# A change to a kernel

A Trainium2 kernel in raw Bass. Each change is traced through the code before it is run; then its result is given, and at the end why.

## The inputs

From the reference program:

~~~python
D_MODEL = 1024
BATCH = 1
SEQ = 512
DEPTH = 1
CTX_LEN = 256
GRID_W = 64
ROPE_BASE = 10000.0
NORM_EPS = 1e-6
DA_HEADS = 4
DA_QK_DIM = 64
DA_V_DIM = 2 * DA_QK_DIM
DA_WIDTH = DA_HEADS * DA_V_DIM
Q_BLOCK = 128
GLA_HEADS = 4
GLA_K_DIM = 64
GLA_V_DIM = 128
GLA_WIDTH = GLA_HEADS * GLA_V_DIM
GLA_GATE_RANK = 16
GLA_GATE_TAU = 16.0
GLA_CHUNK = 64
MIX_WIDTH = DA_WIDTH + GLA_WIDTH
IN_PROJ_SIZES = (DA_HEADS * 2 * DA_QK_DIM, DA_HEADS * 2 * DA_QK_DIM, DA_WIDTH,
                 GLA_HEADS * GLA_K_DIM, GLA_HEADS * GLA_K_DIM, GLA_WIDTH, GLA_WIDTH,
                 GLA_GATE_RANK, GLA_GATE_RANK)
IN_PROJ_DIM = sum(IN_PROJ_SIZES)
N_GROUPS = 4
EXPERTS_PER_GROUP = 8
N_EXPERTS = N_GROUPS * EXPERTS_PER_GROUP
TOP_K = 2
EXPERT_HIDDEN = 512
DISPATCH_BLOCK = 128
DEPTH_2 = 2
N_BRANCHES = 3
NA_HEADS = 8
NA_HEAD_DIM = 64
NA_WIDTH = NA_HEADS * NA_HEAD_DIM
NA_WIN_H = 8
NA_WIN_W = 16
GM_GROUPS = 4
GM_CHUNK = 128
GM_GROUP_DIM = 128
MLA_HEADS = 8
MLA_Q_RANK = 256
def setup_inputs(seed=0):
    out = dict(first_inputs(seed))
    for name, value in second_inputs(seed + 1).items():
        if name != "x":
            out[name + "_2"] = value
    return out
def setup_inputs(seed=0):
    import zlib
    import numpy as np
    out = dict(_drawn_inputs(seed))
    spreads = {}
    factors = {'norm_mix_g': 7.044,
     'norm_ffn_g': 3.747,
     'da_lambda': 8.0,
     'da_subln_g': 8.0,
     'gla_gate_b': 5.829,
     'gla_norm_g': 8.0,
     'router_group_b': 8.0,
     'router_expert_b': 7.042,
     'final_norm_g': 2.71,
     'ctx_2': 3.259,
     'g_norm1_2': 8.0,
     'g_norm2_2': 4.594,
     'na_q_gain_2': 8.0,
     'na_k_gain_2': 8.0,
     'na_rpb_2': 34.104,
     'gm_ln_g_2': 8.0,
     'gm_ln_b_2': 8.0,
     'gm_b_s_2': 8.0,
     'mla_cq_gain_2': 8.0,
     'mla_ckv_gain_2': 8.0,
     'mla_q_gain_2': 8.0,
     'mla_k_gain_2': 8.0}
    for name, (base, spread) in spreads.items():
        noise = np.random.default_rng([zlib.crc32(name.encode()), seed]).standard_normal(out[name].shape)
        drawn = base * np.exp(spread * noise) if base else spread * noise
        out[name] = jnp.asarray(drawn.astype(out[name].dtype))
    for name, factor in factors.items():
        out[name] = (out[name] * factor).astype(out[name].dtype)
    return out
~~~

## The kernel

This version passes the check below. Parts that the changes do not touch are left out, as marked.

~~~python
import math
from contextlib import ExitStack
import numpy as np
import concourse.bass as bass
from concourse import mybir
F32 = mybir.dt.float32
F32R = mybir.dt.float32r
I32 = mybir.dt.int32
U32 = mybir.dt.uint32
ALU = mybir.AluOpType
ACT = mybir.ActivationFunctionType
AX = mybir.AxisListType.X
P = 128
D = 1024
KT = D // P
TL, TC = 4, 2
TA = TL + TC
# ... lines 18 to 29 left out
C_ID, C_TF, C_TB, C_BLK, C_US, C_CH = 0, 128, 256, 384, 512, 640
# ... lines 31 to 66 left out
class Plan:
    def __init__(self, n, owners):
        self.mm0, self.own, self.val = n["mm"], owners, []
        for o in owners:
            if o != "-":
                n[o] += 1
            self.val.append(n.get(o, 0))
        n["mm"] += len(owners)
    def done(self, i):
        return self.mm0 + i + 1
def program(nc, I, out):
    ctx = ExitStack()
    with ctx:
        at = {}
        def sb(name, shape, dt=F32):
            t = ctx.enter_context(nc.sbuf_tensor(name, shape, dt))
            at[name] = nc.sbuf_base - 4 * shape[-1] * (shape[1] if len(shape) > 2 else 1)
# ... lines 84 to 86 left out
        def sem(name):
            return ctx.enter_context(nc.semaphore(name))
        ring = sb("ring", [P, 2 * HALF])
        xl = sb("xl", [P, TA, D])
        hT = sb("hT", [P, KT * NTOK])
# ... lines 92 to 95 left out
        ps = ctx.enter_context(nc.psum_tensor("ps", [P, 8 * BANK], F32))
        hT_hi, hT_lo = over("hT_hi", "hT", 0, 6144), over("hT_lo", "pj", 12288, 6144)
        h1_hi, h1_lo = over("h1_hi", "pj", 6144, 6144), over("h1_lo", "xl", 0, 6144)
        w_hi, w_lo = over("w_hi", "Z", 0, 4096), over("w_lo", "Z", 4096, 4096)
        hm_lo = over("hm_lo", "xl", 0, 6144)
# ... lines 101 to 104 left out
        hTk = hT[:, :].rearrange("p (k n) -> p k n", k=KT)
        pjt = pj[:, :].rearrange("p (t n) -> p t n", t=TA)
        def bank(b, n=BANK):
            return ps[:, b * BANK:b * BANK + n]
        def C(at, n=P):
            return cst[:, at:at + n]
        ident = C(C_ID)
        cols = small[:, 0:R_ALL]
        modc = small[:, 252:540].rearrange("p (l n) -> p l n", l=3)
        Ac = small[:, 540:636].rearrange("p (l w n k) -> p l w n k", l=3, w=2, n=2)
        st = small[:, 640:1240]
        xspill = nc.dram_tensor("xspill", (P, TA * D), F32, kind="Internal").ap()
        modp = nc.dram_tensor("modp", (3, 2, 6 * D), F32, kind="Internal").ap()
        modd = nc.dram_tensor("modd", (3, 2, 6 * D), F32, kind="Internal").ap()
        hTd = nc.dram_tensor("hTd", (P, KT * NTOK), F32, kind="Internal").ap()
        xnd = nc.dram_tensor("xnd", (TL * P, D), F32, kind="Internal").ap()
        ybuf = nc.dram_tensor("ybuf", (NBLK * CAP, D), F32, kind="Internal").ap()
        al_lo, zo_hi, pj_r = over("al_lo", "Z", 0, 6144), over("zo_hi", "Z", 4096, 2048), over("pj_r", "pj", 0, TA * PW)
# ... lines 123 to 129 stand in the diff
        EV = {"a": evac_a, "v": evac_v}
        slot_in = [sem("slot0_in"), sem("slot1_in")]
        params_in, cols_in, mod_st = sem("params_in"), sem("cols_in"), sem("mod_st")
# ... lines 133 to 139 stand in the diff
        proj_in = [sem("proj_slot0_in"), sem("proj_slot1_in")]
        x_out, x_back = sem("x_out"), sem("x_back")
        yhi_ok, ylo_ok = sem("yhi_ok"), sem("ylo_ok")
        mring_in = [sem(f"merge_slot{i}_in") for i in range(4)]
        r_ok, k_sq, kq_ok = sem("r_ok"), sem("k_sq"), sem("kq_ok")
        modq_in, modq_T = sem("modq_in"), sem("modq_T")
        mod_done, mod_out, modT_done, modc_ok = sem("mod_done"), sem("mod_out"), sem("modT_done"), sem("modc_ok")
        modb_ok, modd_in, cols_done, cols_ok = sem("modb_ok"), sem("modd_in"), sem("cols_done"), sem("cols_ok")
        x_in = sem("x_in")
        silu_c = sem("silu_c")
        sumsq, var, std, xn_ok = sem("sumsq"), sem("var"), sem("std"), sem("xn_ok")
# ... lines 151 to 169 left out
        def tally():
            return {k: 0 for k in ("mm", "a", "v", "fence", "chunk", "ss", "var", "std", "xn", "at", "a2v", "v2a", "v2p", "prm")}
# ... lines 172 to 201 left out
        def load_mod(eng, c):
# ... lines 203 to 205 left out
            slot, ready, _ = mod_slot(c)
# ... lines 207 to 262 left out
        def act_mod_turn(act):
            act.wait_ge(modT_done, 2)
            act.activation(modr[0:96, :], bank(6, 3 * P)[0:96, :], ACT.Copy).then_inc(modb_ok, 1)
# ... lines 266 to 268 left out
        def sp_first(sp):
            sp.dma_start(cst[:, :], I["cst"]).then_inc(params_in, 16)
            sp.dma_start(xl[:, 0:TL, :], I["x"][0].rearrange("(t p) d -> p t d", p=P)).then_inc(x_in, 16)
            sp.dma_start(xl[:, TL:TA, :], I["ctx"][0].rearrange("(t p) d -> p t d", p=P)).then_inc(x_in, 16)
            for c in range(EARLY):
                load_mod(sp, c)
        def pe_first(pe):
# ... lines 276 to 285 left out
            nc.tensor.transpose(bank(5, 32), modq, ident[0:32, 0:32]).then_inc(modq_T, 1)
        def act_first(act, n):
            act.wait_ge(cols_done, 1)
            act.activation(cols, bank(0, R_ALL), ACT.Copy).then_inc(cols_ok, 1)
# ... lines 290 to 294 left out
        def dve_first(dve, n):
            dve_stats(dve, n, TA)
            for t in range(TA):
                nc.vector.tensor_scalar(XE(t), xl[:, t, :], st[:, 32 + t:33 + t], None, ALU.mult).then_inc(xn_ok, 1)
# ... lines 299 to 330 left out
        xn = [Z[:, D:2 * D], Z[:, 2 * D:3 * D]]
        def plan_norm(n, nt):
            return Plan(n, "av" * nt)
        def pe_norm(pe, n, nt, keep=None, each=None):
            p = plan_norm(n, nt)
            for t in range(nt):
                pe.wait_ge(xn_ok, n["xn"] + t + 1)
# ... lines 338 to 350 left out
        XE = lambda t: Z[:, D * t:D * t + D]
# ... lines 352 to 360 left out
        def act_norm(act, n, nt, l, m, early=False):
# ... lines 362 to 365 left out
            for t in range(nt):
                i = 2 * t
                act.wait_ge(mm_done, p.done(i))
                for k in range(4):
                    last = act.activation(hTk[:, k, 128 * t:128 * t + 128], bank(i % 4)[:, 128 * k:128 * k + 128], ACT.Identity,
                                          scale=Ac[:, l, t // TL, m, k:k + 1],
                                          bias=modc[:, l, 48 * (t // TL) + 24 * m + k:48 * (t // TL) + 24 * m + k + 1])
# ... lines 373 to 381 left out
        def dve_norm(dve, n, nt, l, m, keep=None, early=False):
# ... lines 383 to 385 left out
            for t in range(nt + 1):
                if t < nt and not early:
# ... lines 388 to 390 left out
                    nc.vector.tensor_scalar(dst, xl[:, t, :], st[:, 32 + t:33 + t], None, ALU.mult).then_inc(xn_ok, 1)
                if t >= 1:
# ... lines 393 to 395 left out
                    for k in range(4):
                        kk = 4 + k
# ... lines 398 to 438 left out
        ALLT, LAT = tuple(range(TA)), tuple(range(TL))
# ... lines 440 to 445 left out
        N1T = lambda i: pj[:, 512 * i:512 * i + 512]
# ... lines 447 to 461 left out
        def sp_lin1(sp, n, rel):
            p = plan_lin1(n)
            for x in range(N1 + 1):
# ... lines 465 to 470 left out
                c0, c1, _ = BL1[x // 2]
# ... lines 472 to 491 left out
        def pe_lin1(pe, n):
# ... lines 493 to 513 left out
            for g, (c0, c1) in enumerate(((0, 512), (512, 768))):
                i = 32 + g
                pe.wait_ge(EV[p.own[i - 6]], p.val[i - 6])
                for k in range(KT):
                    last = three(bank(i % 6, c1 - c0)[0:32, :], w1_hi[:, 32 * k:32 * k + 32], w1_lo[:, 32 * k:32 * k + 32],
                                 hhk[:, k, c0:c1], hmk[:, k, c0:c1], k == 0, k == KT - 1)
                last.then_inc(mm_done, 1)
        ROPE_AT = (4, 5, 6, 8)
        def act_lin1(act, n, p):
            q = 0
            act_lambda(act, n)
            for x in range(N1):
                j, half = x // 2, x % 2
                for m, t in enumerate(BL1[j][2]):
# ... lines 528 to 536 left out
            act.activation(lrt[0][0:32, :], bank(32 % 6)[0:32, :], ACT.Copy).then_inc(evac_a, 1)
        def dve_lin1(dve, n, p):
# ... lines 539 to 541 left out
            for x in range(N1):
                j, half = x // 2, x % 2
                if x in ROPE_AT:
# ... lines 545 to 548 left out
                    for i, c in enumerate((DQ, DK)):
                        dve_rope(dve, t, hv(c, 8, 64)(t), 8, 16, C_R1C, C_R1S, pjt[:, 2 * i, GR:GR + 512], pjt[:, 2 * i + 1, GR:GR + 512])
                    dve.drain()
                for m, t in enumerate(BL1[j][2]):
# ... lines 553 to 555 left out
                        dve_put(*BL1[j][:2], t, bank(i % 6)).then_inc(evac_v, 1)
                    q += 1
                    if q % 8 == 0:
                        dve_mod(dve, q // 8)
                dve_split1(dve, x + 2)
            dve.wait_ge(mm_done, p.done(33))
            nc.vector.tensor_copy(lrt[1][0:32, :], bank(33 % 6, 256)[0:32, :]).then_inc(evac_v, 1)
            for r in lrt:
                nc.vector.memset(r[32:33, :], 1.0)
# ... lines 565 to 620 stand in the diff
            return nc.vector.tensor_copy(pjt[:, t, c0:c1], b)
        kT = [Z[:, 0:768], Z[:, 768:1536]]
        qT = [Z[:, 1536:2304], Z[:, 2304:3072]]
        qz = [[Z[:, 1536:2304], Z[:, 2304:3072]], [hT[:, 4608:5376], hT[:, 5376:6144]]]
        EB = [[Z[:, 3072 + 1536 * u + 768 * m:3840 + 1536 * u + 768 * m] for m in range(2)] for u in range(2)]
        ET = [Z[:, 6144:6912], Z[:, 6912:7680]]
        class Attn:
            def __init__(self, n, heads, units):
                self.heads, self.units = heads, units
                self.nm = 2 if units[0]["combine"] else 1
                self.split = units[0]["rows"][0] == (0, 64)
                self.depth = 2 if self.nm == 2 else 4
                self.preps = [(h, side, ts) for h, (_, _, qts, _) in enumerate(heads) for side in ("k", "q")
                              for ts in ((0, 1, 2, 3), (4, 5)) if side == "k" or set(ts) <= set(qts)]
                first = {}
                for i, u in enumerate(units):
# ... lines 637 to 639 left out
                for j, (h, _, _) in enumerate(self.preps):
                    k = seen[h] = seen.get(h, -1) + 1
                    self.at.setdefault(-1 if h == 0 else first[h - 1] + k, []).append(j)
                c = lambda key, k=1: n.__setitem__(key, n.get(key, 0) + k) or n[key]
                self.s, self.e, self.mx, self.free, self.t, self.et, self.a, self.o, self.y = ([] for _ in range(9))
                for u in units:
                    for _ in range(self.nm):
# ... lines 647 to 649 left out
                        self.free.append((s_free_v, c("sf")) if u["bias"] is not None else (e_ok, n["e"]))
# ... lines 651 to 662 left out
        def pe_attn(pe, n, heads, units):
            A = Attn(n, heads, units)
            def prep(j):
                h, side, ts = A.preps[j]
                rows_, src, _, _ = heads[h]
# ... lines 668 to 691 left out
            def transp(i):
# ... lines 693 to 697 left out
                E = A.E(i, 0)
# ... lines 699 to 732 left out
        def prep_out(eng, A, j, who):
# ... lines 734 to 736 left out
            rows_, _, _, gain = A.heads[h]
# ... lines 738 to 754 left out
        def act_attn(act, n, heads, units):
            A = Attn(n, heads, units)
            def exps(i):
                u = units[i]
                k0 = 128 * u["keys"][0]
                for m in range(A.nm):
# ... lines 761 to 764 left out
                    E = A.E(i, m)[:, k0:768]
# ... lines 766 to 768 left out
            def et(i):
# ... lines 770 to 774 left out
                act.activation(ET[i % 2][:, 0:512], bank(4), ACT.Copy).then_inc(et_a, 1)
# ... lines 776 to 784 left out
        def dve_attn(dve, n, heads, units, lam=None, tables=None):
            A = Attn(n, heads, units)
            def maxima(i):
                u = units[i]
                k0 = 128 * u["keys"][0]
                for m in range(A.nm):
# ... lines 791 to 793 left out
                    if u["bias"] is not None:
                        if i >= A.depth:
                            dve.wait_ge(t_done, A.t[i - A.depth][1])
                        E = A.E(i, m)
                        dve.wait_ge(tb_ok, tables + u["head"] + 1)
                        u["bias"](E, ps[:, 1024 * (g % 2):1024 * (g % 2) + 768]).then_inc(s_free_v, 1)
# ... lines 800 to 803 left out
                    nc.vector.tensor_scalar(stat(i, m), stat(i, 6 + m), -1.0 if u["bias"] is not None else -u["scale"],
                                            None, ALU.mult).then_inc(mx_ok, 1)
            def norms(i):
# ... lines 807 to 810 left out
                if u["combine"]:
# ... lines 812 to 815 left out
                    nc.vector.scalar_tensor_tensor(E0, E0, stat(i, 4), E1, ALU.mult, ALU.subtract).then_inc(a_ok, 1)
# ... lines 817 to 847 left out
        def da_spec():
            def src(h):
                return lambda side, t: pjt[:, t, (DK if side == "k" else DQ) + 128 * h:(DK if side == "k" else DQ) + 128 * h + 128]
            heads = [(P, src(h), LAT, None) for h in range(4)]
            units = [dict(head=h, rows=((0, 64), (64, 128)), qt=t, keys=ALLT, bias=None, scale=64 ** -0.5, combine=True,
# ... lines 853 to 869 left out
        def rms_heads(eng, who, n, tiles, view, H, dh, gain, mul=1.0, at=0):
# ... lines 871 to 940 left out
        def act_gates(act, n):
# ... lines 942 to 950 left out
            for b in range(2):
                act.activation(sp_[:, 3 * b:3 * b + 3, :], sp_[:, 3 * b:3 * b + 3, :], ACT.Ln, bias=1.0).then_inc(a2v, 1)
# ... lines 953 to 1004 left out
        def act_dec(act, n):
            p = plan_dec(n)
            for (kind, t, j), i in DECO.items():
# ... lines 1008 to 1011 left out
                if kind == "t":
                    act.activation(kiT[:, t, :], bank(5), ACT.Copy).then_inc(evac_a, 1)
                elif j == 0:
# ... lines 1015 to 1017 left out
                    act.activation(ex[t % 2][1], bank((2 * t) % 4), ACT.Exp, scale=-1 / 16).then_inc(evac_a, 1)
                else:
                    act.activation(ex[t % 2][2], bank((2 * t + 1) % 4), ACT.Exp, scale=1 / 16).then_inc(evac_a, 1)
            act.wait_ge(mm_done, p.done(len(DECO)))
            act.activation(dec, bank(6, 48), ACT.Exp, scale=1 / 16).then_inc(evac_a, 1)
# ... lines 1023 to 1055 left out
        def act_states(act, n):
            p = plan_st(n)
            for i, ci in enumerate(ORD):
                act.wait_ge(mm_done, p.done(i))
                act.activation(Z[:, 512 * ci:512 * ci + 512], bank(i % 8), ACT.Copy).then_inc(evac_a, 1)
# ... lines 1061 to 1145 left out
        def act_glao(act, n):
            p = plan_o(n)
            for t in range(TL):
                for par in range(2):
                    act.wait_ge(mm_done, p.done(6 * t + 5))
                    act.activation(pjt[:, t, DK:DK + 512].rearrange("p (q a n) -> p a q n", q=2, a=2)[:, par],
                                   bank(4 + 2 * (t % 2) + par, 256).rearrange("p (q n) -> p q n", q=2), ACT.Copy).then_inc(evac_a, 1)
# ... lines 1153 to 1168 left out
        def each_turn(eng, n, who, nk, tiles, dst):
            p = plan_turn(n, nk, tiles)
            i = 0
            for t in tiles:
                for k0 in range(0, nk, 4):
                    if p.own[i] == who:
                        eng.wait_ge(mm_done, p.done(i))
                        b = bank(i % 8).rearrange("p (k n) -> p k n", k=4)
                        if who == "a":
                            nc.scalar.activation(dst(k0, t), b, ACT.Copy).then_inc(evac_a, 1)
# ... lines 1179 to 1203 left out
        def act_turn3(act, n, nt, q):
            p = plan_turn3(n, nt)
            for i in range(2 * nt):
                t, h = i // 2, i % 2
                act.wait_ge(mm_done, p.done(i))
                act.activation(hhk[:, 4 * h:4 * h + 4, P * t:P * t + P], bank(i % 8).rearrange("p (k n) -> p k n", k=4), ACT.Copy).then_inc(turn_hi, 1)
            act_out(act, q, 0)
        def dve_turn3(dve, n, nt, q):
            p = plan_turn3(n, nt)
            for i in range(2 * nt):
                t, h = i // 2, i % 2
                dve.wait_ge(turn_hi, p.g0 + i + 1)
                nc.vector.tensor_tensor(al(nt)[:, 4 * h:4 * h + 4, P * t:P * t + P], bank(i % 8).rearrange("p (k n) -> p k n", k=4),
                                        hhk[:, 4 * h:4 * h + 4, P * t:P * t + P], ALU.subtract).then_inc(evac_v, 1)
# ... lines 1218 to 1226 left out
        def sp_out(sp, n, rel, w, blocks, q, f0=None):
# ... lines 1228 to 1231 left out
            for x in range(4):
                if x == 3:
                    if f0 is not None:
                        sp.wait_ge(stage_done, f0 + 4 * 8)
                        sp.dma_start(xl[:, :, :].rearrange("p t d -> p (t d)"), xspill).then_inc(x_back, 16)
# ... lines 1237 to 1241 left out
        def act_out(act, q, x, p=None, nt=None):
# ... lines 1243 to 1245 left out
            act.activation(out_hi(q, x), W1[x % 3].rearrange("p (k n) -> p k n", n=512), ACT.Copy).then_inc(wo_hi_ok, 1)
        def dve_out(dve, q, x):
            dve.wait_ge(wo_hi_ok, 4 * q + x + 1)
            nc.vector.tensor_tensor(out_lo(x), W1[x % 3].rearrange("p (k n) -> p k n", n=512), out_hi(q, x), ALU.subtract).then_inc(wo_lo_ok, 1)
        def pe_out(pe, n, blocks, q):
            p, nt = plan_lin(n, blocks), len(blocks[0][2])
            for x in range(4):
                nb, kh = x // 2, x % 2
                pe.wait_ge(wo_lo_ok, 4 * q + x + 1)
                for t in blocks[0][2]:
# ... lines 1256 to 1258 left out
                    for k in range(4):
                        kk = 4 * kh + k
# ... lines 1261 to 1270 left out
        def dve_resid(dve, n, blocks, q, back):
            p, nt = plan_lin(n, blocks), len(blocks[0][2])
            tmp = [Z[:, 7168:7680], Z[:, 7680:8192]]
            n["gate"] = n.get("gate", 0) + 32
            dve_out(dve, q, 1)
            for nb, (c0, c1, ts, *_) in enumerate(blocks):
# ... lines 1277 to 1280 left out
                for t in ts:
                    i = nt * nb + t
                    dve.wait_ge(mm_done, p.done(i))
                    nc.vector.tensor_tensor(tmp[i % 2], bank(i % 8), gtb[:, t // TL, c0:c1], ALU.mult).then_inc(evac_v, 1)
# ... lines 1285 to 1536 left out
        def act_moe(act):
            nit = trips(act)
            with act.Fori(0, nit) as i:
                act.wait_ge(xt_done, 2 * i + 3)
                for k in range(4):
                    last = act.activation(xgT[:, k, :], bank(0)[:, 128 * k:128 * k + 128], ACT.Identity,
                                          scale=fA[:, k:k + 1], bias=fsh[:, k:k + 1])
# ... lines 1544 to 1662 left out
        def sp_proj(sp, n, l, rel, f0):
            R = Proj(n, l)
# ... lines 1665 to 1678 left out
        def proj_width(l, R, x):
            j, k0, k1, _ = R.pieces[x]
# ... lines 1681 to 1689 left out
        def pool_proj(pool, n, l):
            R = Proj(n, l)
# ... lines 1692 to 1701 left out
        def pe_proj(pe, n, l):
            R = Proj(n, l)
            for x, (j, k0, k1, g0) in enumerate(R.pieces):
                c0, c1, ts, _ = BL2[l][j]
# ... lines 1706 to 1734 left out
        def act_project(act, n, l):
            R = Proj(n, l)
# ... lines 1737 to 1819 left out
        def na_spec(l):
            return dict(tq=TQ[l], rows=[slice(0, 64), slice(64, 128)], tiled=True, scale=64 ** -0.5, E=EBN, ET=ETN,
# ... lines 1822 to 1825 left out
                        bias=lambda p, x, t: tbt[p][:, 896 * x + 64 * (6 - 2 * t):896 * x + 64 * (6 - 2 * t) + 512],
                        v=lambda p, x, kt: pjt[:, kt, NV + 128 * p + 64 * x:NV + 128 * p + 64 * x + 64],
                        y=lambda p, t: pjt[:, t:t + 2, NQ + P * p:NQ + P * p + P])
        def mla_spec(l):
            return dict(tq=TQ[l], rows=[slice(0, 96), slice(0, 96)], tiled=False, scale=96 ** -0.5, E=EBM, ET=ETM,
# ... lines 1831 to 1836 left out
                        bias=None,
                        v=lambda p, x, kt: pjt[:, kt, 128 * (2 * p + x) + 64:128 * (2 * p + x) + 128],
                        y=lambda p, t: pjt[:, t:t + 2, GMV + P * p:GMV + P * p + P])
        class Pairs:
# ... lines 1841 to 1893 left out
            def weights(self, u, x):
                E = self.S["E"][u % len(self.S["E"])][x]
# ... lines 1896 to 1902 left out
            def target(self, ci):
# ... lines 1904 to 1910 left out
                _, u, j = c
# ... lines 1912 to 1916 left out
        def pe_pairs(pe, n, S):
# ... lines 1918 to 1947 left out
            def chunk(ci):
# ... lines 1949 to 1951 left out
                if c[0] == "P":
                    _, b, _ = A.target(ci)
# ... lines 1954 to 1956 left out
                        last = nc.tensor.transpose(b[:, P * i:P * i + P], S["src"](c[1], c[2], t, *c[4:]), ident)
                else:
                    _, u, j = c
# ... lines 1960 to 1994 left out
        def chunk_out(eng, A, ci, who):
# ... lines 1996 to 2000 left out
            if who == "a":
                nc.scalar.activation(dst, src, ACT.Copy, **({} if gain is None else {"scale": gain})).then_inc(et_a, 1)
# ... lines 2003 to 2006 left out
        def act_pairs(act, n, S):
            A = Pairs(n, S)
            def exps(u, x):
                act.wait_ge(mx_ok, A.mx0 + 2 * u + (2 if S["tiled"] else x + 1))
                E, bias = A.weights(u, x), stat2(u, 0, x)
                if u >= len(S["E"]):
                    act.wait_ge(t_done, A.t0 + A.last[u - len(S["E"])] + 1)
                if A.ups[u][1] >= TL:
                    act.activation(E, A.ctx(u, x), ACT.Exp, bias=bias, scale=S["scale"], accum_out=stat2(u, 1, x)).then_inc(e_ok, 1)
                elif S["tiled"]:
                    act.activation(E[:, 512:768], A.ctx(u, x), ACT.Exp, bias=bias, scale=S["scale"], accum_out=stat2(u, 2, x))
                    act.activation(E[:, 0:512], E[:, 0:512], ACT.Exp, bias=bias, scale=S["scale"], accum_out=stat2(u, 1, x)).then_inc(e_ok, 1)
                else:
                    act.activation(E, A.region(u, x), ACT.Exp, bias=bias, scale=S["scale"], accum_out=stat2(u, 1, x)).then_inc(e_ok, 1)
            for i, cs in enumerate(A.steps):
# ... lines 2022 to 2030 left out
                if A.vs[i] and A.vs[i][-1][1] == 5:
                    g = A.vs[i][-1][0]
                    act.wait_ge(o_done, A.o0 + g + 1)
                    act.activation(S["y"](*A.ups[2 * g]), bank(6 + g % 2, 256).rearrange("p (k n) -> p k n", k=2), ACT.Copy).then_inc(y_ok, 1)
        def dve_pairs(dve, n, S, tables=None):
            A = Pairs(n, S)
            def maxima(u, x):
# ... lines 2038 to 2049 left out
                    nc.vector.tensor_tensor_reduce(A.weights(u, x)[:, 0:512], A.lat(u, x), S["bias"](p, x, t), 1.0, stat2(u, 5, x),
                                                   ALU.add, ALU.max, stat2(u, 6, x))
# ... lines 2052 to 2054 left out
                nc.vector.tensor_scalar(stat2(u, 0, x), stat2(u, 6, x), -S["scale"], None, ALU.mult).then_inc(mx_ok, 1)
# ... lines 2056 to 2084 left out
        def pool_pairs(pool, n, S, l):
# ... lines 2086 to 2090 left out
            for u in range(A.U):
                pool.wait_ge(r_ok, A.r0 + u + 1)
                for x in range(2):
                    E = A.weights(u, x)
# ... lines 2095 to 2119 left out
        def act_gm(act, n, l):
            p = plan_gm(n, l)
            act.wait_ge(mm_done, p.done(0))
            act.activation(wsT, bank(7), ACT.Copy).then_inc(evac_a, 1)
# ... lines 2124 to 2293 left out
        def merge_round(act, p, l, j, y):
# ... lines 2295 to 2300 left out
            act.activation(wm_hi[:, 2048 * y:2048 * y + 2048], mring[x % 4], ACT.Copy).then_inc(wr_ok, 1)
        def pool_merge(pool, n, l):
            merge_counts(n, l)
            for x in range(1, 18):
                n["wr"] += 1
                pool.wait_ge(wr_ok, n["wr"])
                pool.tensor_tensor(mr_lo[:, 2048 * (x % 4):2048 * (x % 4) + 2048], mring[x % 4], wm_hi[:, 2048 * (x % 3):2048 * (x % 3) + 2048],
                                   ALU.subtract).then_inc(w_lo_ok, 1)
        def pe_merge(pe, n, l):
            p = merge_counts(n, l)
            nt = len(TQ[l])
            def half(j, y, b, t):
                for k in range(4):
                    kk = 4 * y + k
# ... lines 2315 to 2344 left out
        def act_merge(act, n, l):
            p = merge_counts(n, l)
            nt = len(TQ[l])
            def yhi(u):
# ... lines 2349 to 2352 left out
                act.activation(YMH[u % 2], YB4(u // nt % 3, u % nt), ACT.Copy).then_inc(yhi_ok, 1)
# ... lines 2354 to 2356 left out
            act.activation(hT_hi[:, 0:3072], hT[:, 0:3072], ACT.Copy).then_inc(hh_back[0], 1)
# ... lines 2358 to 2374 left out
        def dve_merge(dve, n, l):
            p = merge_counts(n, l)
            nt = len(TQ[l])
            def ylo(u):
# ... lines 2379 to 2381 left out
                nc.vector.tensor_tensor(YML[u % 2], YB4(u // nt % 3, u % nt), YMH[u % 2], ALU.subtract).then_inc(ylo_ok, 1)
# ... lines 2383 to 2398 left out
                if b:
                    dve.drain()
                    nc.vector.tensor_tensor(a, a, mtmp[u % 2], ALU.add)
        hhk = hT_hi[:, :].rearrange("p (k n) -> p k n", k=KT)
        hlk = hT_lo[:, :].rearrange("p (k n) -> p k n", k=KT)
        hmk = hm_lo[:, :].rearrange("p (k n) -> p k n", k=KT)
        XM = lambda t: pj[:, D * t:D * t + D]
        NTMP = lambda i: Z[:, 512 * i:512 * i + 512]
# ... lines 2407 to 2430 stand in the diff
            act.dma_start(xspill[:, 0:nt * D], xl[:, 0:nt, :].rearrange("p t d -> p (t d)")).then_inc(x_out, 16)
            for t in range(nt // 2):
                act.activation(JUNK[0], xl[:, t, :], ACT.Square, accum_out=st[:, t:t + 1])
                act.drain()
            act.activation(st[:, 16:16 + nt // 2], st[:, 0:nt // 2], ACT.Copy).then_inc(sumsq, 1)
# ... lines 2436 to 2461 stand in the diff
                V.tensor_tensor_reduce(JUNK[1 + t - na], xl[:, t, :], xl[:, t, :], 1.0, st[:, 40:41], ALU.mult, ALU.add, st[:, 16 + t:17 + t])
            dve.drain()
            n["ss"] += 1
            dve.wait_ge(sumsq, n["ss"])
            V.tensor_scalar(st[:, 8:8 + nt], st[:, 16:16 + nt], 1.0 / D, EPS, ALU.mult, ALU.add).then_inc(var, 1)
            n["std"] += 1
# ... lines 2468 to 2507 stand in the diff
        yacc = pj[:, 0:6144].rearrange("p (t n) -> p t n", t=TA)
        rl = [Z[:, 8192:8704], Z[:, 8704:9216]]
        sqr = [Z[:, 9216:9728], Z[:, 9728:10240]]
        FH = D * 4 // 512
        class Ffn:
            def __init__(self, n, l):
                self.base = {k: n.get(k, 0) for k in ("fr", "fo", "fh", "fp")}
                spans = ((0, 512), (512, 768))[:2 if len(TQ[l]) > TL else 1]
                steps = [("h", 0)] + [x for hb in range(1, FH) for x in (("h", hb), ("y", hb - 1))] + [("y", FH - 1)]
                i, h, self.pieces, self.hcount, self.kind = 0, 0, [], [], []
                self.h_end = {}
                for kind, hb in steps:
                    for half in range(2):
                        gs = []
                        for what in ([(2 * half + m, c) for m in range(2) for c in spans] if kind == "h" else list(TQ[l])):
                            gs.append((i, what))
                            h += kind == "h"
                            self.hcount.append(h)
                            self.kind.append(kind)
                            i += 1
                        self.pieces.append((kind, hb, half, gs))
                    if kind == "h":
# ... lines 2530 to 2534 left out
        def sp_ffn(sp, n, rel, l):
            F = Ffn(n, l)
            for x, (kind, hb, half, _) in enumerate(F.pieces):
# ... lines 2538 to 2543 left out
                if kind == "h":
# ... lines 2545 to 2550 left out
        def pe_ffn(pe, n, l):
            F = Ffn(n, l)
            for x, (kind, hb, half, groups) in enumerate(F.pieces):
                if x:
                    pe.wait_ge(w_lo_ok, F.base["fp"] + x)
                if kind == "y":
                    pe.wait_ge(h1_lo_ok, F.base["fh"] + F.h_end[hb])
                for i, what in groups:
                    if i >= 8:
                        if F.kind[i - 8] == "h":
                            pe.wait_ge(h1_read, F.base["fr"] + F.hcount[i - 8])
                        else:
                            pe.wait_ge(out_read, F.base["fo"] + i - 7 - F.hcount[i - 8])
# ... lines 2564 to 2581 left out
        def act_ffn(act, n, l):
            F = Ffn(n, l)
            def split(x):
# ... lines 2585 to 2589 left out
                act.activation(WHI[x % 2], raw[x % 4], ACT.Copy).then_inc(w_hi_ok, 1)
# ... lines 2591 to 2594 left out
            for x, (kind, hb, half, groups) in enumerate(F.pieces):
                if kind == "h":
                    for i, (m, (c0, c1)) in groups:
                        act.wait_ge(mm_done, F.plan.done(i))
                        u = F.hcount[i] - 1
                        if u >= 2:
                            act.wait_ge(h1_lo_ok, F.base["fh"] + u - 1)
                        r = rl[u % 2][:, 0:c1 - c0]
                        act.activation(r, bank(i % 8, c1 - c0), ACT.Relu).then_inc(h1_read, 1)
                        act.drain()
                        act.activation(H1[hb % 2][0][:, m, c0:c1], r, ACT.Square).then_inc(h1_hi_ok, 1)
                split(x + 2)
                if kind == "h" and hb == FH - 1 and half == 1:
# ... lines 2608 to 2610 left out
                    act.wait_ge(h1_lo_ok, n["fh"])
                    load_gate(act, l + 1, 5)
        def dve_ffn(dve, n, l):
            F = Ffn(n, l)
            seen = F.base["fh"]
            def split(x):
# ... lines 2617 to 2619 left out
                nc.vector.tensor_tensor(WLO[x % 2], raw[x % 4], WHI[x % 2], ALU.subtract).then_inc(w_lo_ok, 1)
# ... lines 2621 to 2623 left out
            for x, (kind, hb, half, groups) in enumerate(F.pieces):
                for i, what in groups:
                    if kind == "h":
# ... lines 2627 to 2629 left out
                        dve.wait_ge(h1_read, F.base["fr"] + u + 1)
# ... lines 2631 to 2633 left out
                        dve.wait_ge(h1_hi_ok, seen)
                        nc.vector.tensor_tensor(H1[hb % 2][1][:, m, c0:c1], q, H1[hb % 2][0][:, m, c0:c1], ALU.subtract).then_inc(h1_lo_ok, 1)
                    else:
                        dve.wait_ge(mm_done, F.plan.done(i))
                        y = yacc[:, what, 512 * half:512 * half + 512]
                        if hb == 0:
                            nc.vector.tensor_copy(y, bank(i % 8)).then_inc(out_read, 1)
                        else:
                            nc.vector.tensor_tensor(y, y, bank(i % 8), ALU.add).then_inc(out_read, 1)
# ... lines 2643 to 2800 left out
        def _(sp):
# ... lines 2802 to 2806 left out
            sp.dma_start(xl[:, 0:TL, :], I["x"][0].rearrange("(t p) d -> p t d", p=P)).then_inc(x_again, 16)
# ... lines 2808 to 2813 left out
            sp.dma_start(xl[:, TL:TA, :], I["ctx_2"][0].rearrange("(t p) d -> p t d", p=P)).then_inc(x_in, 16)
# ... lines 2815 to 2820 left out
            for t in range(TL):
                sp.wait_ge(xn_ok, TA + t + 1)
# ... lines 2823 to 2838 left out
        def _(pool):
# ... lines 2840 to 2883 left out
        def _(pe):
# ... lines 2885 to 2914 left out
        def _(act):
# ... lines 2916 to 2954 left out
        def _(dve):
# ... lines 2956 to 3010 left out
~~~

## The check

Each version is built for the chip and then run in the instruction-level simulator with its race detector on. The run must end, and the outputs must be finite and agree with the reference within bounds. A version can fail by a data race, a semaphore race, a deadlock, NaN or inf, wrong values, a read of memory that it has not written, or a refusal by the build. The simulator fills memory that was never written with NaN and refuses most reads of bytes that still belong to an earlier tile.

## Change 1, to the kernel above

~~~diff
--- before.py
+++ after.py
@@ -123,7 +123,7 @@
         stage_done = sem("stage_done")
         wo_in, wo_hi_ok, wo_lo_ok, wo_half, turn_hi = [sem(f"wo_slot{i}_in") for i in range(3)], sem("wo_hi_ok"), sem("wo_lo_ok"), sem("wo_half"), sem("turn_hi")
         w1_in, w1_hi_ok, w1_lo_ok, w1_half = [sem(f"w1_slot{i}_in") for i in range(3)], sem("w1_hi_ok"), sem("w1_lo_ok"), sem("w1_half")
-        t1_a, t1_v, hi1_a, hi1_v = sem("t1_a"), sem("t1_v"), sem("hi1_a"), sem("hi1_v")
+        t1_a, hi1_a, hi1_v = sem("t1_a"), sem("hi1_a"), sem("hi1_v")
         grg_ok, fin_ok = sem("grg_ok"), sem("fin_ok")
         w2z, x_again = sem("w2z"), sem("x_again")
         mm_done, evac_a, evac_v = sem("mm_done"), sem("evac_a"), sem("evac_v")
@@ -133,7 +133,7 @@
         modr_in, mod_in = [sem(f"modr{l}_in") for l in range(3)], [sem(f"mod_slot{i}_in") for i in range(6)]
         raw_in, w_hi_ok, w_lo_ok = [sem(f"raw_slot{i}_in") for i in range(4)], sem("w_hi_ok"), sem("w_lo_ok")
         hh_ok, ht_tmp, h1_read, out_read, h1_hi_ok, h1_lo_ok = (sem(x) for x in ("hh_ok", "ht_tmp", "h1_read", "out_read", "h1_hi_ok", "h1_lo_ok"))
-        rstd_ok, xn_p, ht_tmp_v, hh_v = sem("rstd_ok"), sem("xn_p"), sem("ht_tmp_v"), sem("hh_v")
+        rstd_ok, xn_p, xn_a, hh_v = sem("rstd_ok"), sem("xn_p"), sem("xn_a"), sem("hh_v")
         half_used, hh_back = sem("half_used"), [sem("hh_back_a"), sem("hh_back_v")]
         wr_ok = sem("wr_ok")
         first_hi_ok, first_lo_ok = sem("first_piece_hi_ok"), sem("first_piece_lo_ok")
@@ -565,56 +565,78 @@
             dve_lambda(dve, n)
         def plan_norm1(n):
             return Plan(n, "-" * (2 * TA))
+        def units_of(nt):
+            return [("x", k) for k in range(KT)] + [("c", k) for k in range(0, KT, 2) if nt > TL]
+        def by_act(i):
+            return i % 3 == 2
+        def low_by_dve(i, nu):
+            return i in ((5, 8, 10, 11) if nu == 12 else (4, 6, 7))
+        def hi_done(i, g0):
+            if by_act(i):
+                return g0[1] + i // 3 + 1
+            return g0[2] + i - i // 3 + 1
+        def turn_unit(pe, i, kind, k, src):
+            for a in range(4):
+                t, kk = (a, k) if kind == "x" else (TL + a % 2, k + a // 2)
+                last = nc.tensor.transpose(bank(i % 8)[:, P * a:P * a + P], src(t)[:, P * kk:P * kk + P], ident)
+            last.then_inc(mm_done, 1)
+        def unit_parts(kind, k):
+            return [(slice(0, 512), k, 0, slice(0, 512))] if kind == "x" else [(slice(256 * a, 256 * a + 256), k + a, 1, slice(512, 768)) for a in range(2)]
+        def unit_of(hk, kind, k):
+            return hk[:, k, 0:512] if kind == "x" else hk[:, k:k + 2, 512:768]
+        def unit_tmp(tmp, kind):
+            return tmp if kind == "x" else tmp.rearrange("p (k n) -> p k n", k=2)
+        def act_unit(act, i, kind, k, l, m, out_):
+            for sl, kk, w, _ in unit_parts(kind, k):
+                c = 48 * w + 24 * m + kk
+                o = out_[:, sl] if len(out_.shape) == 2 else out_[:, kk, unit_parts(kind, k)[0][3]]
+                last = act.activation(o, bank(i % 8)[:, sl], ACT.Identity, scale=Ac[:, l, w, m, kk:kk + 1], bias=modc[:, l, c:c + 1])
+            return last
+        def dve_unit(i, kind, k, l, m, hk):
+            for sl, kk, w, cols_ in unit_parts(kind, k):
+                c = 48 * w + 24 * m + kk
+                last = nc.vector.tensor_scalar(hk[:, kk, cols_], bank(i % 8)[:, sl], Ac[:, l, w, m, kk:kk + 1], modc[:, l, c:c + 1], ALU.mult, ALU.add)
+            return last
         def pe_norm1(pe, n):
             p = plan_norm1(n)
-            for t in range(TA):
-                pe.wait_ge(xn_ok, n["xn"] + t + 1)
-                for h in range(2):
-                    i = 2 * t + h
-                    if i >= 8:
-                        pe.wait_ge((t1_a, t1_v)[h], t - 3)
-                    for k in range(4):
-                        last = nc.tensor.transpose(bank(i % 8)[:, P * k:P * k + P], XE(t)[:, 512 * h + P * k:512 * h + P * k + P], ident)
-                    last.then_inc(mm_done, 1)
+            pe.wait_ge(xn_ok, n["xn"] + TA)
+            for i, (kind, k) in enumerate(units_of(TA)):
+                if i >= 8:
+                    pe.wait_ge(t1_a, i - 7)
+                    pe.wait_ge(hi1_a if by_act(i - 8) else hi1_v, hi_done(i - 8, (0, 0, 0)))
+                turn_unit(pe, i, kind, k, XE)
             n["xn"] += TA
         def act_norm1(act, n):
             p = plan_norm1(n)
             n["xn"] += TA
-            for t in range(TA):
-                act.wait_ge(mm_done, p.done(2 * t))
-                for k in range(4):
-                    c = 48 * (t // TL) + k
-                    last = act.activation(N1T(2 * t)[:, P * k:P * k + P], bank(2 * t % 8)[:, P * k:P * k + P], ACT.Identity,
-                                          scale=Ac[:, 0, t // TL, 0, k:k + 1], bias=modc[:, 0, c:c + 1])
-                last.then_inc(t1_a, 1)
-                act.drain()
-                act.activation(hhk[:, 0:4, P * t:P * t + P], N1T(2 * t).rearrange("p (k n) -> p k n", k=4), ACT.Copy).then_inc(hi1_a, 1)
-                if t == 2:
+            for i, (kind, k) in enumerate(units_of(TA)):
+                act.wait_ge(mm_done, p.done(i))
+                act_unit(act, i, kind, k, 0, 0, N1T(i)).then_inc(t1_a, 1)
+                if by_act(i):
+                    act_unit(act, i, kind, k, 0, 0, hhk).then_inc(hi1_a, 1)
+                if i == 5:
                     act_split1(act, None, 0)
-        def rest1(eng, i):
-            t, h = i // 2, i % 2
-            eng.wait_ge((hi1_a, hi1_v)[h], t + 1)
-            eng.tensor_tensor(hmk[:, 4 * h:4 * h + 4, P * t:P * t + P], N1T(i).rearrange("p (k n) -> p k n", k=4),
-                              hhk[:, 4 * h:4 * h + 4, P * t:P * t + P], ALU.subtract)
+        def rest1(eng, i, kind, k):
+            eng.wait_ge(t1_a, i + 1)
+            eng.wait_ge(hi1_a if by_act(i) else hi1_v, hi_done(i, (0, 0, 0)))
+            eng.tensor_tensor(unit_of(hmk, kind, k), unit_tmp(N1T(i), kind), unit_of(hhk, kind, k), ALU.subtract)
         def dve_norm1(dve, n):
             p = plan_norm1(n)
-            for t in range(TA):
-                dve.wait_ge(mm_done, p.done(2 * t + 1))
-                for k in range(4):
-                    c = 48 * (t // TL) + 4 + k
-                    last = nc.vector.tensor_scalar(N1T(2 * t + 1)[:, P * k:P * k + P], bank((2 * t + 1) % 8)[:, P * k:P * k + P],
-                                                   Ac[:, 0, t // TL, 0, 4 + k:5 + k], modc[:, 0, c:c + 1], ALU.mult, ALU.add)
-                last.then_inc(t1_v, 1)
-                dve.drain()
-                nc.vector.tensor_copy(hhk[:, 4:8, P * t:P * t + P], N1T(2 * t + 1).rearrange("p (k n) -> p k n", k=4)).then_inc(hi1_v, 1)
-                if t == 3:
+            units = units_of(TA)
+            for i, (kind, k) in enumerate(units):
+                if not by_act(i):
+                    dve.wait_ge(mm_done, p.done(i))
+                    dve_unit(i, kind, k, 0, 0, hhk).then_inc(hi1_v, 1)
+                if i == 9:
                     dve_split1(dve, 0)
-            for i in range(2, 2 * TA, 3):
-                rest1(dve, i)
+            for i, (kind, k) in enumerate(units):
+                if low_by_dve(i, len(units)):
+                    rest1(dve, i, kind, k)
         def pool_norm1(pool):
-            for i in range(2 * TA):
-                if i % 3 != 2:
-                    rest1(pool, i)
+            units = units_of(TA)
+            for i, (kind, k) in enumerate(units):
+                if not low_by_dve(i, len(units)):
+                    rest1(pool, i, kind, k)
         def act_put(c0, c1, t, b):
             return nc.scalar.activation(pjt[:, t, c0:c1], b, ACT.Copy)
         def dve_put(c0, c1, t, b):
@@ -2407,24 +2429,23 @@
         JUNK = [pj[:, 6144 + D * i:7168 + D * i] for i in range(4)]
         def plan_split(n, nt):
             p = Plan(n, "-" * (2 * nt))
-            p.g0 = n.get("split", 0)
-            n["split"] = p.g0 + nt
+            p.call, p.xa, p.g0 = n.get("split", 0), n.get("xa", 0), n.get("splits", (0, 0, 0))
+            a = sum(by_act(i) for i in range(2 * nt))
+            n["split"], n["xa"], n["splits"] = p.call + 1, p.xa + nt // 2 - 1, (p.g0[0] + 2 * nt, p.g0[1] + a, p.g0[2] + 2 * nt - a)
             return p
         def pe_norm_split(pe, n, nt, m):
             p = plan_split(n, nt)
-            for t in range(nt):
-                if t % 2 == 0:
-                    pe.wait_ge(xn_ok, n["xn"] + t // 2 + 1)
-                else:
-                    pe.wait_ge(xn_p, p.g0 // 2 + t // 2 + 1)
-                for h in range(2):
-                    i = 2 * t + h
-                    if i >= 8:
-                        pe.wait_ge((ht_tmp, ht_tmp_v)[h], p.g0 + t - 3)
-                    for k in range(4):
-                        last = nc.tensor.transpose(bank(i % 8)[:, 128 * k:128 * k + 128],
-                                                   XM(t)[:, 512 * h + 128 * k:512 * h + 128 * k + 128], ident)
-                    last.then_inc(mm_done, 1)
+            pe.wait_ge(xn_ok, n["xn"] + 2)
+            pe.wait_ge(xn_p, p.call + 1)
+            pe.wait_ge(xn_a, p.xa + 1)
+            for i, (kind, k) in enumerate(units_of(nt)):
+                if i == 8:
+                    pe.wait_ge(xn_ok, n["xn"] + 3)
+                    pe.wait_ge(xn_a, p.xa + 2)
+                if i >= 8:
+                    pe.wait_ge(ht_tmp, p.g0[0] + i - 7)
+                    pe.wait_ge(hh_ok if by_act(i - 8) else hh_v, hi_done(i - 8, p.g0))
+                turn_unit(pe, i, kind, k, XM)
             n["xn"] += nt // 2
         def act_norm_split(act, n, nt, l, m):
             p = plan_split(n, nt)
@@ -2436,26 +2457,24 @@
             n["var"] += 1
             act.wait_ge(var, n["var"])
             act.activation(st[:, 24:24 + nt], st[:, 8:8 + nt], ACT.Sqrt).then_inc(std, 1)
-            for t in range(nt):
-                act.wait_ge(mm_done, p.done(2 * t))
-                for k in range(4):
-                    c = 48 * (t // TL) + 24 * m + k
-                    last = act.activation(NTMP(2 * t)[:, 128 * k:128 * k + 128], bank(2 * t % 8)[:, 128 * k:128 * k + 128], ACT.Identity,
-                                          scale=Ac[:, l, t // TL, m, k:k + 1], bias=modc[:, l, c:c + 1])
-                last.then_inc(ht_tmp, 1)
-                act.drain()
-                act.activation(hhk[:, 0:4, 128 * t:128 * t + 128], NTMP(2 * t).rearrange("p (k n) -> p k n", k=4), ACT.Copy).then_inc(hh_ok, 1)
+            act.wait_ge(rstd_ok, p.call + 1)
+            for t in range(3, nt, 2):
+                act.activation(XM(t), xl[:, t, :], ACT.Copy, scale=st[:, 32 + t:33 + t]).then_inc(xn_a, 1)
+            for i, (kind, k) in enumerate(units_of(nt)):
+                act.wait_ge(mm_done, p.done(i))
+                act_unit(act, i, kind, k, l, m, NTMP(i)).then_inc(ht_tmp, 1)
+                if by_act(i):
+                    act_unit(act, i, kind, k, l, m, hhk).then_inc(hh_ok, 1)
             act.wait_ge(x_out, 16 * (2 * l - 1 + m))
-        def norm_rest(eng, m, g0, i):
-            t, h = i // 2, i % 2
-            lo = (hmk, hlk)[m]
-            eng.wait_ge((hh_ok, hh_v)[h], g0 + t + 1)
-            eng.tensor_tensor(lo[:, 4 * h:4 * h + 4, 128 * t:128 * t + 128], NTMP(i).rearrange("p (k n) -> p k n", k=4),
-                              hhk[:, 4 * h:4 * h + 4, 128 * t:128 * t + 128], ALU.subtract)
+        def norm_rest(eng, m, g0, i, kind, k):
+            eng.wait_ge(ht_tmp, g0[0] + i + 1)
+            eng.wait_ge(hh_ok if by_act(i) else hh_v, hi_done(i, g0))
+            eng.tensor_tensor(unit_of((hmk, hlk)[m], kind, k), unit_tmp(NTMP(i), kind), unit_of(hhk, kind, k), ALU.subtract)
         def dve_norm_split(dve, n, nt, l, m):
             p = plan_split(n, nt)
             V = nc.vector
             na = nt // 2
+            units = units_of(nt)
             V.memset(st[:, 40:41], 0.0)
             dve.drain()
             for t in range(na, nt):
@@ -2468,40 +2487,33 @@
             dve.wait_ge(std, n["std"])
             V.reciprocal(st[:, 32:32 + nt], st[:, 24:24 + nt]).then_inc(rstd_ok, 1)
             dve.drain()
-            def scale(t):
+            for t in range(0, nt, 2):
                 V.tensor_scalar(XM(t), xl[:, t, :], st[:, 32 + t:33 + t], None, ALU.mult).then_inc(xn_ok, 1)
-            scale(0)
-            scale(2)
-            for t in range(nt):
-                if t == 1 and nt > 4:
-                    scale(4)
-                dve.wait_ge(mm_done, p.done(2 * t + 1))
-                for k in range(4):
-                    kk = 4 + k
-                    c = 48 * (t // TL) + 24 * m + kk
-                    last = V.tensor_scalar(NTMP(2 * t + 1)[:, 128 * k:128 * k + 128], bank((2 * t + 1) % 8)[:, 128 * k:128 * k + 128],
-                                           Ac[:, l, t // TL, m, kk:kk + 1], modc[:, l, c:c + 1], ALU.mult, ALU.add)
-                last.then_inc(ht_tmp_v, 1)
-                dve.drain()
-                V.tensor_copy(hhk[:, 4:8, 128 * t:128 * t + 128], NTMP(2 * t + 1).rearrange("p (k n) -> p k n", k=4)).then_inc(hh_v, 1)
+            for i, (kind, k) in enumerate(units):
+                if not by_act(i):
+                    dve.wait_ge(mm_done, p.done(i))
+                    dve_unit(i, kind, k, l, m, hhk).then_inc(hh_v, 1)
             if m == 0:
                 dve.wait_ge(x_out, 16 * (2 * l - 1))
-                dve.wait_ge(xn_p, (p.g0 + nt) // 2)
-            for i in range(2, 2 * nt, 3):
-                norm_rest(dve, m, p.g0, i)
+                dve.wait_ge(xn_p, p.call + 1)
+                dve.wait_ge(xn_a, p.xa + na - 1)
+            for i, (kind, k) in enumerate(units):
+                if low_by_dve(i, len(units)):
+                    norm_rest(dve, m, p.g0, i, kind, k)
         def pool_norm_split(pool, n, nt, l, m):
             p = plan_split(n, nt)
-            n["rstd"] = n.get("rstd", 0) + 1
-            pool.wait_ge(rstd_ok, n["rstd"])
-            for t in range(1, nt, 2):
-                pool.tensor_scalar(XM(t), xl[:, t, :], st[:, 32 + t:33 + t], 1.0, ALU.mult, ALU.mult).then_inc(xn_p, 1)
+            n["xnv"] = n.get("xnv", 0) + nt // 2
+            units = units_of(nt)
+            pool.wait_ge(rstd_ok, p.call + 1)
+            pool.tensor_scalar(XM(1), xl[:, 1, :], st[:, 33:34], 1.0, ALU.mult, ALU.mult).then_inc(xn_p, 1)
             if m == 0:
                 pool.drain()
                 pool.wait_ge(x_out, 16 * (2 * l - 1))
-                pool.wait_ge(xn_ok, TA + TL + (p.g0 + nt) // 2)
-            for i in range(2 * nt):
-                if i % 3 != 2:
-                    norm_rest(pool, m, p.g0, i)
+                pool.wait_ge(xn_ok, TA + TL + n["xnv"])
+                pool.wait_ge(xn_a, p.xa + nt // 2 - 1)
+            for i, (kind, k) in enumerate(units):
+                if not low_by_dve(i, len(units)):
+                    norm_rest(pool, m, p.g0, i, kind, k)
         WHI = [w_hi[:, 2048 * i:2048 * i + 2048] for i in range(2)]
         WLO = [w_lo[:, 2048 * i:2048 * i + 2048] for i in range(2)]
         H1 = [[h[:, 3072 * i:3072 * i + 3072].rearrange("p (m n) -> p m n", m=4) for h in (h1_hi, h1_lo)] for i in range(2)]
~~~

### Trace

1. The hunks in order.
- Hunk 1 drops semaphore `t1_v`.
- Hunk 2 replaces `ht_tmp_v` by `xn_a`.
- Hunk 3 adds unit helpers and rewrites `pe_norm1`, `act_norm1`, `rest1`, `dve_norm1`, `pool_norm1`. It touches banks `i % 8`, `N1T(i)`, `hhk`, `hmk`, `t1_a`, `hi1_a`, `hi1_v`, `mm_done`.
- Hunk 4 rewrites `plan_split` (`call`, `xa`, triple `g0`) and the waits of `pe_norm_split`.
- Hunk 5 rewrites the tail of `act_norm_split` (ScalarE scales `XM(3)`, `XM(5)`, evacuates every unit) and `norm_rest`.
- Hunk 6 rewrites the tails of `dve_norm_split` and `pool_norm_split`: `XM`, `hhk`, `xn_ok`, `xn_p`, `xn_a`, `hh_v`.

2. Units. With `TA = 6`, `units_of(6)` gives eight "x" units (k = 0..7) and four "c" units (k = 0, 2, 4, 6), 12 in all, equal to `2 * TA` in `plan_norm1`. With nt = 4 there are 8 units, equal to `2 * nt`. The `mm_done` tallies agree.

3. Layout. Unit 0 transposes tiles 0..3, column block 0, into bank 0 columns 0..511; `unit_of` is `hk[:, 0, 0:512]`. Unit 8 is ("c", 0): a = 0..3 gives (t, kk) = (4,0), (5,0), (4,1), (5,1). `unit_parts` maps bank columns 0:256 to kk = 0 and 256:512 to kk = 1, w = 1, destination 512:768. Unit 11 is k = 6, kk = 6, 7, bank 3. The `modc` column is `48*w + 24*m + kk`, at most 79 of 96. `unit_tmp` views the temp as [2, 256], matching `hk[:, k:k+2, 512:768]`. Layout holds.

4. Counts of `hi_done`. `by_act` is true for i = 2, 5, 8, 11, giving `hi1_a` values 1, 2, 3, 4. For VectorE units i = 0, 1, 3, 4, 6, 7, 9, 10, `i - i//3 + 1` is 1, 2, 3, 4, 5, 6, 7, 8. These equal the increment order on each engine.

5. Bank reuse by TensorE in `pe_norm1`. For i = 8: `pe.wait_ge(t1_a, 1)` and `hi1_v >= 1`, both readers of bank 0. For i = 10: `t1_a >= 3`, `hi1_a >= 1`, both ScalarE reads of bank 2. For i = 11: `t1_a >= 4`, `hi1_v >= 3` for unit 3. The write-after-read on each bank is closed by these two waits.

6. Who reads bank `i % 8` after `mm_done`? In the old code ScalarE read banks `2 * t % 8` and VectorE banks `(2 * t + 1) % 8`, never the same one. In the new code, `act_norm1` runs for every i:
`act.wait_ge(mm_done, p.done(i))` then `act_unit(act, i, kind, k, 0, 0, N1T(i))`, which reads `bank(i % 8)[:, sl]`.
`dve_norm1` runs, when `not by_act(i)`:
`dve.wait_ge(mm_done, p.done(i))` then `dve_unit(i, kind, k, 0, 0, hhk)`, which reads `bank(i % 8)[:, sl]`.
For i = 0 both engines are released by the same value `p.done(0)` and both read bank 0, columns 0..511, all 128 partitions.

7. Does any wait order the two reads? `dve_norm1` has no wait on `t1_a` before `dve_unit`; its first wait on `t1_a` is inside `rest1`, after the whole unit loop. `act_norm1` has no wait on `hi1_v` at all. The bodies of `act_split1` (called at i = 5) and `dve_split1` (called at i = 9) are left out, but both calls come after unit 0. The Trainium skill, "PSUM — Partial Sum Buffer", states that two different engines on one bank and quadrant at once raise a collision error, a ScalarE read against a VectorE read included, and that colliding readers mostly get wrong data; guarding must be by bank and quadrant. So units 0, 1, 3, 4 at least, and 6, 7, 9, 10 unless the unseen split waits happen to order them, carry an unordered ScalarE read and VectorE read of one bank. This is a PSUM bank conflict, present in the program on every schedule, first at unit 0, bank 0.

8. The same pattern in the split norm: `act_unit(..., NTMP(i))` and `dve_unit(..., hhk)` each wait only on `mm_done >= p.done(i)`, and `dve_norm_split` first waits on `ht_tmp` in `norm_rest`. The conflict repeats in every call.

9. Removed drains. The old `act.drain()` and `dve.drain()` guarded a same-engine read of the temp. The new hi instruction reads the bank, not the temp, so that hazard has gone with them. `rest1` now waits on `t1_a >= i + 1` for `N1T(i)` and on `hi_done(i)` for `hhk`; both of its inputs are covered. GpSimd touches only SBUF there.

10. `hmk` lies over `xl`. In `rest1` the write follows `t1_a`, which follows `mm_done`, which follows `xn_ok >= n["xn"] + TA`, so all six reads of `xl` by `dve_first` are finished. In the split norm with m = 0, VectorE waits on `x_out`, `xn_p >= call + 1` and `xn_a >= xa + na - 1` (2 more for nt = 6, 1 for nt = 4), and GpSimd on `xn_ok >= TA + TL + n["xnv"]` and the same `xn_a`. For the first call with nt = 6 that is 10 + 3 = 13, equal to the old `10 + (0 + 6)//2`.

11. `XM` producers. VectorE writes tiles 0, 2, 4, GpSimd tile 1, ScalarE tiles 3, 5. Before unit 0 TensorE waits on `xn_ok + 2` (tiles 0, 2), `xn_p`, `xn_a + 1` (tile 3); at i = 8 on `xn_ok + 3` (tile 4) and `xn_a + 2` (tile 5). ScalarE reads `st[:, 32 + t]` after `act.wait_ge(rstd_ok, p.call + 1)`. `xn_a` rises by `len(range(3, nt, 2))`, 2 or 1, equal to `nt // 2 - 1`. No cycle: ScalarE scales before its first `mm_done` wait, and VectorE scales all three tiles before its own.

12. Legality. `act.activation(..., ACT.Copy, scale=<pointer>)` is the form that `chunk_out` builds when `gain` is given. `dve_unit` has one PSUM tensor input and two fp32 pointer scalars. `hhk` is now written from PSUM by `tensor_scalar` and by an Identity activation; the dtype that `over` gives `hT_hi` is left out, so the printed lines show no refusal. Callers that might still name `t1_v` or `ht_tmp_v` are not among the printed lines; one semaphore fewer is allocated.

13. Values. Hi comes from VectorE's multiply-add and the temp from ScalarE's fused form; lo is temp minus hi, so hi plus lo still equals the temp up to rounding.

14. Weighing. Counts, layout, reuse waits and `xl` overlays close. The one fault shown by the printed lines is the unordered pair of reads of `bank(i % 8)` by ScalarE and VectorE, met first at unit 0 of the first norm. The remaining doubt is whether the detector counts a read against a read; since the chip treats it as a collision and the check lists bank conflicts, the forecast is a failure by data race on PSUM bank 0.

Verdict before the run: it fails with a data race (chance of passing: 17 in 100).

### Result

The version failed with a data race.

~~~text
PsumBankConflict: PSUM bank conflict (core 0): Activation READ(ps) and the earlier DVE READ(ps) both use PSUM bank 0, partitions 0-31, and nothing orders them: the earlier instruction is DVE instruction #16 and engine Activation is only synchronized with DVE instructions through #15.
Prior Instruction I-20193 : DVE TensorScalarPtr wait:S[mm_done]>=1 out=[dt.float32r@hT_hi_49_set:[[6144, 128], [1, 512]]] in=[dt.float32@ps_set:[[4096, 128], [1, 512]], dt.float32@small_set+540:[[1296, 128], [1, 1]], dt.float32@small_set+252:[[1296, 128], [1, 1]]] op0=AluOpType.mult reverse0=False op1=AluOpType.add reverse1=False apply_transpose=False is_tensor_scalar_addr=False is_scalar_tensor_tensor=False is_tensor_tensor_scan=False negate_second_output=False  update:S[hi1_v]++1
Current Instruction I-16742 : ACT Activation wait:S[mm_done]>=1 out=[dt.float32@pj_set:[[18624, 128], [1, 512]]] in=[dt.float32@ps_set:[[4096, 128], [1, 512]], dt.float32@small_set+252:[[1296, 128], [1, 1]], dt.float32@small_set+540:[[1296, 128], [1, 1]], 0] func=ActivationFunctionType.Identity  update:S[t1_a]++1
~~~

## Trying a fix

Steps 6 to 8 found this: the named DVE read (`hi1_v`) and Activation read (`t1_a`) of bank 0 both wait only on `mm_done >= 1`. A repair that keeps both engines on a unit's bank must order each shared-bank pair, in `dve_norm_split` too; waiting on ScalarE's existing temp increment does so.

~~~diff
--- before.py
+++ after.py
@@ -627,4 +627,5 @@
                 if not by_act(i):
                     dve.wait_ge(mm_done, p.done(i))
+                    dve.wait_ge(t1_a, i + 1)
                     dve_unit(i, kind, k, 0, 0, hhk).then_inc(hi1_v, 1)
                 if i == 9:
@@ -2493,4 +2494,5 @@
                 if not by_act(i):
                     dve.wait_ge(mm_done, p.done(i))
+                    dve.wait_ge(ht_tmp, p.g0[0] + i + 1)
                     dve_unit(i, kind, k, l, m, hhk).then_inc(hh_v, 1)
             if m == 0:
~~~

ScalarE raises `t1_a` or `ht_tmp` once per unit, so `i + 1`, or `p.g0[0] + i + 1`, places VectorE's read after ScalarE's. TensorE already waits for both before reuse. ScalarE waits for unit i only on `mm_done`, so the printed lines show no cycle. The risk is in left-out lines: the split helpers, or a later phase that counts `hi1_a`, `hi1_v`, `hh_ok` or `hh_v` in the old way. That risk is moderate. Chance of passing: 82 in 100.

The patched version passed the check.

The run confirms that the patch clears the reported pair, which the added wait on `t1_a` orders, and that the left-out counts feared in the forecast did no harm; the patched version was not run on a chip. The patch cures the fault: each shared bank is read by ScalarE first. It gives up the overlap of the two engines on one unit. The wait in `dve_norm_split` was not tested alone.

## Why change 1 failed

The deciding rule is in the Trainium skill, "PSUM — Partial Sum Buffer": two engines may not use one bank and quadrant at once, reads included. The original kernel was protected by parity: ScalarE read `2 * t % 8`, VectorE `(2 * t + 1) % 8`.

A chip would be harmed too (not run): overlapping reads raise `PSUM_COLLISION` and mostly return wrong data.

The trace in hindsight. Steps 6 and 7 decided it. Two side remarks are false, and neither changes the forecast. Step 14 says that the check lists bank conflicts, but the printed check names a data race and no bank conflict; the result shows that a bank conflict is counted as a data race. Step 13 takes hi from VectorE alone, but where `by_act(i)` holds ScalarE writes `hhk` through `act_unit`. The result settles the doubt of step 14: the detector counts a read against a read. It also settles step 12: the build accepted the kernel, and `hT_hi` is float32r. Step 7 left units 6, 7, 9, 10 open on the left-out bodies of `act_split1` and `dve_split1`, step 10 rested on the left-out `over`, and step 12 on left-out callers. The failing run did not report the repeat named in step 8; the patched version orders that place too.

To carry over. When a change redistributes PSUM evacuation between ScalarE and VectorE, list the readers of each bank per unit. Two engines released onto one bank and quadrant by the same matmul semaphore value can collide even if both only read, unless one access is ordered after the other.
